# A change to a kernel

A Trainium2 kernel in Tile. Each change is traced through the code before it is run; then its result is given, and at the end why.

## The inputs

From the reference program:

~~~python
D_MODEL = 1024
BATCH = 1
SEQ = 1024
DEPTH = 1
CHUNK = 64
P_DIM = 256
SB_HEAD_DIM = 64
SB_WIDTH = 3 * D_MODEL // 8
SB_HEADS = SB_WIDTH // SB_HEAD_DIM
SB_QBLOCK = 128
ML_HEADS = 4
ML_WIDTH = 3 * D_MODEL // 8
ML_HEAD_DIM = ML_WIDTH // ML_HEADS
CONV_K = 4
SGU_WIDTH = D_MODEL - SB_WIDTH - ML_WIDTH
SGU_GROUPS = 4
SGU_GROUP_DIM = SGU_WIDTH // SGU_GROUPS
SGU_BLOCK = 128
IN_SPLITS = (SB_WIDTH, SB_WIDTH, SB_WIDTH, ML_WIDTH, ML_WIDTH, ML_WIDTH, ML_WIDTH, ML_HEADS, ML_HEADS, SGU_WIDTH, SGU_WIDTH)
N_IN = 3 * SB_WIDTH + 4 * ML_WIDTH + 2 * ML_HEADS + 2 * SGU_WIDTH
N_GROUPS = 4
EXPERTS_PER_GROUP = 8
N_EXPERTS = N_GROUPS * EXPERTS_PER_GROUP
TOP_K = 2
D_EXPERT = D_MODEL // 4
MOE_BLOCK = 512
EPS = 1e-6
kernel_name = "hymba_style_sb_mlstm_gmlp_hmoe_ple"
F32 = jnp.float32
~~~

The reference program's inputs, by name, type and shape:

~~~text
x: float32 [1, 1024, 1024]
p: float32 [1, 1, 1024, 256]
norm1_g: float32 [1, 1024]
w_in: float32 [1, 1024, 3208]
conv_w: float32 [1, 4, 768]
conv_b: float32 [1, 768]
igate_b: float32 [1, 4]
fgate_b: float32 [1, 4]
mnorm_g: float32 [1, 384]
sb_out_g: float32 [1, 384]
sgu_ln_g: float32 [1, 256]
sgu_ln_b: float32 [1, 256]
sgu_w: float32 [1, 4, 128, 128]
sgu_b: float32 [1, 4, 128]
sgu_out_g: float32 [1, 256]
w_out: float32 [1, 1024, 1024]
norm2_g: float32 [1, 1024]
router_gw: float32 [1, 1024, 4]
router_gb: float32 [1, 4]
router_ew: float32 [1, 1024, 32]
router_eb: float32 [1, 32]
w_gate: float32 [1, 32, 1024, 256]
w_up: float32 [1, 32, 1024, 256]
w_down: float32 [1, 32, 256, 1024]
ple_norm_g: float32 [1, 1024]
ple_gate_w: float32 [1, 1024, 1024]
ple_proj_w: float32 [1, 256, 1024]
final_g: float32 [1024]
~~~

## The kernel

This version passes the check below. Parts that the changes do not touch are left out, as marked.

~~~python
import math
from contextlib import ExitStack
import concourse.bass as bass
import concourse.tile as tile
from concourse import mybir
from concourse.bass import ds
from concourse.masks import make_identity
from concourse._compat import with_exitstack
F32 = mybir.dt.float32
F16 = mybir.dt.float16
I32 = mybir.dt.int32
AF = mybir.ActivationFunctionType
OP = mybir.AluOpType
AX = mybir.AxisListType
PSUM = bass.MemoryType.PSUM
DRAM = bass.MemoryType.DRAM
P = 128
S = 1024
D = 1024
NT = S // P
KT = D // P
EPS = 1e-6
SW = 64.0
ISW = 1.0 / SW
# ... lines 25 to 27 left out
HM = 4
# ... lines 29 to 31 left out
NG = 4
# ... lines 33 to 35 left out
NE = 32
EPG = 8
DE = 256
CAP = 128
BIG = 1 << 20
ZCLAMP = 40.0
NB = WM + 8
DEBUG=0
NWS2 = 4
# ... lines 45 to 54 stand in the diff
def hybrid_kernel(ctx, tc, x, p, norm1_g, w_in, conv_w, conv_b, igate_b, fgate_b, mnorm_g, sb_out_g,
                  sgu_ln_g, sgu_ln_b, sgu_w, sgu_b, sgu_out_g, w_out, norm2_g,
                  router_gw, router_gb, router_ew, router_eb, w_gate, w_up, w_down,
                  ple_norm_g, ple_gate_w, ple_proj_w, final_g, out, dbg=None, stop=99):
    nc = tc.nc
    dbg = dbg or {}
    def pool(c, name, bufs=1, side="left", space=None):
        kw = {"space": space} if space is not None else {"side": side, "reuse_waits": "tile"}
        return c.enter_context(tc.tile_pool(name=name, bufs=bufs, **kw))
    const = pool(ctx, "const")
    dram = pool(ctx, "dram", space=DRAM)
    ps = pool(ctx, "ps", 1, space=PSUM)
    small = pool(ctx, "small", 4)
    jk = const.tile([P, D], F16, name="jk")
    turn = {}
    def bank(which, name, dt=F32, n=512):
        i = turn.get(which, 0)
        turn[which] = i + 1
        b = which[i % len(which)]
        return ps.tile([P, n], dt, tag="b" + b, name=name)
    def tap(name, view, src):
        if name in dbg:
            nc.sync.dma_start(view(dbg[name]), src)
    def rows(src, n):
        return bass.AP(tensor=src.tensor, offset=src.offset, ap=[[0, P], [1, n]])
    def rsq(ms, n, cnt, name, tag):
        a = small.tile([P, n], F32, name=name + "a", tag=tag + "a")
        nc.vector.tensor_scalar(a, ms, 1.0 / cnt, EPS, op0=OP.mult, op1=OP.add)
        r = small.tile([P, n], F32, name=name + "r", tag=tag + "r")
        nc.gpsimd.tensor_tensor(r, a, nhalf[:, :n], op=OP.pow)
        return r
    def rnorm(src, n, name, tag):
        ms = small.tile([P, 1], F32, name=name, tag=tag + "m")
        nc.scalar.activation(jk[:, :n], src, AF.Square, accum_out=ms)
        return rsq(ms, 1, n, name, tag)
    def split(hi, lo, src, scale):
        nc.scalar.activation(hi, src, AF.Copy, scale=scale)
        nc.vector.scalar_tensor_tensor(lo, src, scale, hi, op0=OP.mult, op1=OP.subtract)
    def mm3(o, a, w, first, last):
        nc.tensor.matmul(o, a[0], w[0], start=first, stop=False)
        nc.tensor.matmul(o, a[0], w[1], start=False, stop=False)
        nc.tensor.matmul(o, a[1], w[0], start=False, stop=last)
    nc.scalar.preload_act_table_set("natural_log_exp_and_others")
    nhalf = const.tile([P, 8], F32, name="nhalf")
    nc.vector.memset(nhalf, -0.5)
    ident = const.tile([P, P], F32, name="ident")
    make_identity(nc, ident)
    identh = const.tile([P, P], F16, name="identh")
    nc.vector.tensor_copy(identh, ident)
    negm = const.tile([P, P], F16, name="negm")
    nc.vector.memset(negm, 0.0)
    nc.gpsimd.affine_select(negm, negm, pattern=[[-1, P]], compare_op=OP.is_gt, fill=-60000.0,
                            base=0, channel_multiplier=1)
    wmask = const.tile([P, P], F32, name="wmask")
    nc.vector.memset(wmask, 0.0)
    nc.gpsimd.affine_select(wmask, wmask, pattern=[[1, P]], compare_op=OP.is_ge, fill=-1e30,
                            base=0, channel_multiplier=-1)
    tri = const.tile([P, P], F16, name="tri")
    nc.vector.memset(tri, 1.0)
    nc.gpsimd.affine_select(tri, tri, pattern=[[1, P]], compare_op=OP.is_gt, fill=0.0,
                            base=0, channel_multiplier=-1)
    ones = const.tile([P, P], F16, name="ones")
    nc.vector.memset(ones, 1.0)
# ... lines 118 to 125 stand in the diff
    zyc = dram.tile([S, WU], F32, name="zyc")
    mxd = dram.tile([NT * HM, P], F32, name="mxd")
# ... lines 128 to 134 stand in the diff
    def view(off, shape, dt):
        n = math.prod(shape[1:]) * (1 if dt == F16 else 2)
        v = arena[:, off // 2:off // 2 + n]
        if dt != F16:
            v = v.bitcast(dt)
        if len(shape) == 3:
            v = v.rearrange("p (a b) -> p a b", b=shape[2])
        if len(shape) == 4:
            v = v.rearrange("p (a b c) -> p a b c", b=shape[2], c=shape[3])
        return v
    class Slots:
        def __init__(self, **tags):
            self.tags, self.n = tags, dict.fromkeys(tags, 0)
        def tile(self, shape, dt, tag, name=None, bufs=None):
            offs = self.tags[tag]
            self.n[tag] += 1
            return view(offs[(self.n[tag] - 1) % len(offs)], shape, dt)
    hTh = view(0, [P, KT, S], F16)
    hTl = view(16384, [P, KT, S], F16)
# ... lines 154 to 158 left out
        for _ in range(n):
            nc.tensor.matmul(pz[:, :P], tri, ones, start=True, stop=True)
    def load_w(name, cols, tag="wst"):
# ... lines 162 to 164 left out
        parts = []
        def fetch():
            k0 = 2 * len(parts)
            if k0 == KT:
                return
            st = wp.tile([P, 2, NB], F32, tag)
# ... lines 171 to 176 left out
        for _ in wp.tags[tag]:
            fetch()
        return wh, wl, parts, fetch
    def split_w(W):
        def lo(h, l, st):
            nc.vector.scalar_tensor_tensor(l, st, SW, h, op0=OP.mult, op1=OP.subtract)
            W[3]()
        for n in range(KT // 2):
            if n:
                lo(*W[2][n - 1])
            h, l, st = W[2][n]
# ... lines 188 to 190 left out
    def proj(name, m, n, ops, halves=True):
# ... lines 192 to 199 left out
        sl = slice(half * 512, half * 512 + 512)
        return proj(name, m, 512, lambda k: ([w[:, k, c0:c0 + m] for w in W[:2]], (hTh[:, k, sl], hTl[:, k, sl])))
    def projN(name, W, n, t, halves=True):
        sl = slice(t * P, t * P + P)
# ... lines 204 to 217 left out
    at = pool(cA, "at", 2, "right")
# ... lines 219 to 223 left out
        sl = slice(half * 512, half * 512 + 512)
# ... lines 225 to 254 left out
        def load(t):
            xs[t] = xp.tile([P, D], F32, name=f"x{t}", tag="x")
            nc.sync.dma_start(xs[t], x[0, t * P:(t + 1) * P, :])
        def root(t):
            rs[t] = rnorm(xs[t], D, f"r1_{t}", "n1")
        def norm(t):
            nc.vector.scalar_tensor_tensor(xs[t], xs[t], rs[t], g1, op0=OP.mult, op1=OP.mult)
# ... lines 262 to 348 left out
        st = u2.tile([P, NG, 6], F32, name=f"st{i}", tag="st")
# ... lines 350 to 389 left out
        live = []
# ... lines 391 to 405 left out
        nc.scalar.activation(zr, zr, AF.Exp, scale=-1.0)
# ... lines 407 to 446 left out
        nc.scalar.activation(sg, sg, AF.Exp, scale=-1.0)
# ... lines 448 to 456 left out
        R = NT * HM
# ... lines 458 to 466 left out
        pt = bank("012", "grt")
# ... lines 468 to 482 left out
        pt = bank("012", "gre")
# ... lines 484 to 486 left out
        be = mi[:, HM + R:2 * R + HM]
# ... lines 488 to 492 left out
        pt = bank("012", "grm")
# ... lines 494 to 504 left out
        nc.scalar.activation(e3, m0, AF.Exp, scale=-1.0, bias=gb[:, 2:3])
        yield
        pt = bank("012", "grc")
# ... lines 508 to 513 left out
        def fetch(k):
            st = wp.tile([P, D], F32, "wo")
            nc.sync.dma_start(st, w_out[0, k * P:(k + 1) * P, :])
            return st
        live = [fetch(0), fetch(1)]
# ... lines 519 to 524 left out
        def __init__(self, h, i):
            self.h, self.i, self.n = h, i, (i + 1) * P
# ... lines 527 to 588 left out
        def norm(self):
            i = self.i
            r = rnorm(ya[:, i], WA, f"ra{i}", "na")
            yield
            nc.vector.scalar_tensor_tensor(ya[:, i], ya[:, i], r, gy[:, 0:WA], op0=OP.mult, op1=OP.mult)
            tap("y", lambda d: d[i * P:(i + 1) * P, 0:WA], ya[:, i])
    bc = lambda a, n: a.unsqueeze(2).to_broadcast([P, HM, n])
    v97 = lambda a: a[:, :HM * 97].rearrange("p (h d) -> p h d", d=97)
    class Rows:
        def __init__(self, c):
            self.c, self.sl, self.early, self.po = c, slice(c * P, c * P + P), c < 2, {}
        def tile(self, shape, tag, bufs=1):
            if self.early:
                return wp.tile(shape, F32, tag)
            return m3.tile(shape, F32, name=f"{tag}{self.c}", tag=tag, bufs=bufs)
        def bank(self, which, name):
            return bank("012" if self.early else which, name)
# ... lines 606 to 716 left out
        def out_mm(self, nh, j0=0, j1=KT):
# ... lines 718 to 722 left out
        def residual(self, nh):
# ... lines 724 to 726 left out
            ns = slice(nh * 512, nh * 512 + 512)
# ... lines 728 to 738 left out
        def normed(self):
            t = self.c
            nc.vector.scalar_tensor_tensor(self.xt, self.h2, self.r, g2, op0=OP.mult, op1=OP.mult)
            self.hl = o2.tile([P, 2, D], F16, name=f"hl{t}", tag="hl")
# ... lines 743 to 749 left out
        def hidden(self):
            t = self.c
            self.hT = o2.tile([P, 2, KT, P], F16, name=f"h2T{t}", tag="h2T", bufs=1)
            for a in range(2):
                pt = bank("67", f"h2t{t}{a}", F16, 1024)
                for k in range(KT):
                    nc.tensor.transpose(pt[:, k * P:(k + 1) * P], self.hl[:, a, k * P:(k + 1) * P], identh)
                (nc.vector.tensor_copy if a and t < NT - 1 else nc.scalar.copy)(self.hT[:, a], pt.rearrange("p (k t) -> p k t", t=P))
# ... lines 758 to 764 left out
        def route(self):
            t = self.c
            ls = small.tile([P, 36], F32, name=f"ls{t}", tag="ls")
            nc.vector.tensor_reduce(ls, self.pr.rearrange("p a n -> p n a"), axis=AX.X, op=OP.add)
            lt = small.tile([P, 36], F32, name=f"lt{t}", tag="lt")
            nc.vector.scalar_tensor_tensor(lt, ls, ISW, rb, op0=OP.mult, op1=OP.add)
            tap("lg", lambda d: d[self.sl, :], lt)
            sm = self.sm = lambda n, name, dt=F32: small.tile([P, n], dt, name=f"{name}{t}", tag=name)
            gl = lt[:, 0:4]
            gm = sm(1, "gm")
            nc.vector.tensor_reduce(gm, gl, axis=AX.X, op=OP.max)
            eq = sm(4, "eq")
            nc.vector.scalar_tensor_tensor(eq, gl, gm, wi, op0=OP.is_equal, op1=OP.mult)
            top = sm(1, "top")
            nc.vector.tensor_reduce(top, eq, axis=AX.X, op=OP.max)
            nc.vector.tensor_scalar(eq, eq, top, -1e30, op0=OP.is_lt, op1=OP.mult)
            self.lt, self.gm, self.eq = lt, gm, eq
        def choose(self):
            t, sm, lt, eq = self.c, self.sm, self.lt, self.eq
            el = lt[:, 4:36]
            em = sm(NE, "em")
            nc.vector.tensor_tensor(em.rearrange("p (g e) -> p g e", e=EPG), el.rearrange("p (g e) -> p g e", e=EPG),
                                    eq.unsqueeze(2).to_broadcast([P, 4, EPG]), op=OP.add)
            mx = sm(8, "mx")
# ... lines 789 to 799 stand in the diff
        def weights(self):
            t, sm, mx = self.c, self.sm, self.mx
            gx = sm(4, "gx")
            nc.vector.tensor_scalar(gx, self.lt[:, 0:4], self.gm, None, op0=OP.subtract)
            gs = sm(1, "gs")
            nc.scalar.activation(gx, gx, AF.Exp, accum_out=gs)
            dx = sm(1, "dx")
            nc.vector.tensor_tensor(dx, mx[:, 1:2], mx[:, 0:1], op=OP.subtract)
            nc.scalar.activation(dx, dx, AF.Exp)
            dn = sm(1, "den")
            nc.vector.scalar_tensor_tensor(dn, dx, 1.0, gs, op0=OP.add, op1=OP.mult)
            nc.vector.reciprocal(dn, dn)
            nc.vector.tensor_scalar(vf32[:, t, 0, 2:3], dn, ISW, None, op0=OP.mult)
            nc.vector.scalar_tensor_tensor(vf32[:, t, 1, 2:3], dx, ISW, dn, op0=OP.mult, op1=OP.mult)
        def slots(self, which="4"):
            t, sm = self.c, self.sm
            before = T[t - 1] if t else None
            both = bank(which, f"ppos{t}")
            pp_ = both[:, :NE]
            nc.tensor.matmul(pp_, tri, self.Mh, start=True, stop=False)
            nc.tensor.matmul(pp_, ones, Macc, start=False, stop=True)
            if before:
                before.count(both[:, NE:NE + 2])
            at = sm(2, "at")
# ... lines 824 to 827 left out
            slot = sm(NE, "slot")
# ... lines 829 to 838 left out
        def send(self):
# ... lines 840 to 843 left out
            for k in range(2):
                nc.gpsimd.tensor_copy(si[:, k:k + 1], sf[:, k:k + 1])
                s_ = nc.gpsimd.indirect_dma_start(
# ... lines 847 to 851 left out
    def projections():
# ... lines 853 to 860 left out
        W = load_w(*jobs[0][:2])
        for _ in split_w(W):
# ... lines 863 to 891 left out
        done = 0
# ... lines 893 to 948 left out
    ready = [view(o, [P, 2 * D], F32) for o in (0, 8192, 16384, 24576, 32768)]
    gpool = Slots(gh=(40960, 49152), gl=(57344, 65536))
    m3 = pool(cM, "m3", 1)
    cO = ExitStack()
    o2 = pool(cO, "o2", 2, "right")
    lo = pool(cO, "lo", 1, "right")
    o3 = pool(cO, "o3", 2, "right")
    g2 = lo.tile([P, D], F32, name="g2")
    wr = lo.tile([P, KT, 2, 36], F16, name="wr")
    rb = lo.tile([P, 36], F32, name="rb")
    T[0].load_x()
    T[1].load_x()
    nc.gpsimd.dma_start(g2, rows(norm2_g, D))
    wrs = view(65536, [P, KT, 36], F32)
    nc.sync.dma_start(wrs[:, :, 0:4], router_gw[0].rearrange("(k q) n -> q k n", q=P))
    nc.sync.dma_start(wrs[:, :, 4:36], router_ew[0].rearrange("(k q) n -> q k n", q=P))
    split(wr[:, :, 0], wr[:, :, 1], wrs, SW)
    nc.gpsimd.dma_start(rb[:, 0:4], rows(router_gb, 4))
    nc.gpsimd.dma_start(rb[:, 4:36], rows(router_eb, 32))
    fill = view(69632, [P, NE * S // P // 4, 4], I32)
    nc.gpsimd.memset(fill, 0)
# ... lines 970 to 975 stand in the diff
    nc.gpsimd.iota(ei, pattern=[[1, NE]], base=0, channel_multiplier=0, allow_small_or_imprecise_dtypes=True)
# ... lines 977 to 983 stand in the diff
    nc.gpsimd.iota(places, pattern=[[1, P]], base=-S, channel_multiplier=0, allow_small_or_imprecise_dtypes=True)
    marked = lo.tile([P, 2, 2, P], F16, name="marked")
    seen = lo.tile([P, 2], F32, name="seen")
    nc.vector.memset(seen, 0.0)
    tok = lo.tile([P, NT], F16, name="tok")
    nc.gpsimd.iota(tok, pattern=[[P, NT]], base=0, channel_multiplier=1, allow_small_or_imprecise_dtypes=True)
# ... lines 990 to 995 stand in the diff
        def __init__(self, e, w, g, wx=None, tb=None, xg=None):
            self.e, self.w, self.g, self.wx, self.tb, self.xg = e, w, g, wx, tb, xg
            self.st, self.slot, self.xT = [None] * 3, [None] * 3, None
            self.ids = head[:, e:e + 1] if e in (0, 1) else None
        def fetch(self, slot, a, q=nc.sync):
            self.slot[a] = slot
            self.st[a] = slot.rearrange("p (k n) -> p k n", k=KT if a < 2 else 2)
            q.dma_start(self.st[a], self.w[a].rearrange("(k q) n -> q k n", q=P))
        def free(self, a, now=True):
            if now and self.e != "o":
                ready.append(self.slot[a])
        def split_g(self, a, half=None):
            if a == 0 and not half:
                self.gw = [self.g.tile([P, KT, 2 * DE], F16, name=f"g{p_}{self.e}", tag=f"g{p_}") for p_ in "hl"]
            cs = slice(a * DE, (a + 1) * DE)
            ks = slice(0, KT) if half is None else slice(half * 4, half * 4 + 4)
            split(self.gw[0][:, ks, cs], self.gw[1][:, ks, cs], self.st[a][:, ks], SW)
            self.free(a, half != 0)
        def split_d(self):
            if self.e == "o":
                self.dw = [self.g.tile([P, KT, 2 * DE], F16, name=f"d{p_}o", tag=f"g{p_}").rearrange("p k n -> p (k n)")
                           [:, :2 * D].rearrange("p (k n) -> p k n", k=2) for p_ in "hl"]
# ... lines 1018 to 1020 left out
                self.dw = [self.wx.tile([P, 2, D], F16, name=f"d{p_}{self.e}", tag=f"d{p_}", bufs=NDW) for p_ in "hl"]
            split(self.dw[0], self.dw[1], self.st[2], SW)
            self.free(2)
        def gather(self):
            if self.ids is None:
                self.ids = self.tb[:, 0:1]
            nc.gpsimd.indirect_dma_start(
                out=self.xg.rearrange("p a k n -> p (a k n)"), out_offset=None, in_=hn2s,
                in_offset=bass.IndirectOffsetOnAxis(ap=self.ids, axis=0),
                bounds_check=S - 1, oob_is_err=False)
        def room(self):
            return self.wx.tile([P, 2, KT, P], F16, name=f"xT{self.e}", tag="xT", bufs=1)
        def turned(self):
            self.xT = self.xT or self.room()
            for a in range(2):
                pt = bank("01", f"xt{self.e}{a}", F16, 1024)
                for k in range(KT):
                    nc.tensor.transpose(pt[:, k * P:(k + 1) * P], self.xg[:, a, k], identh)
                (nc.vector.tensor_copy if a else nc.scalar.copy)(self.xT[:, a], pt.rearrange("p (k t) -> p k t", t=P))
        def up(self, a=None):
            if not a:
                self.pg = bank("23", f"pg{self.e}")
            cs = slice(0, 2 * DE) if a is None else slice(a * DE, a * DE + DE)
            for k in range(KT):
                mm3(self.pg[:, cs], (self.xT[:, 0, k], self.xT[:, 1, k]), (self.gw[0][:, k, cs], self.gw[1][:, k, cs]),
                    k == 0, k == KT - 1)
        def act(self):
            sg_ = self.wx.tile([P, DE], F32, name=f"sgl{self.e}", tag="sgl", bufs=1)
            nc.scalar.activation(sg_, self.pg[:, :DE], AF.Silu, scale=ISW)
            self.hm = self.wx.tile([P, DE], F32, name=f"hm{self.e}", tag="hm")
            nc.vector.scalar_tensor_tensor(self.hm, self.pg[:, DE:], ISW, sg_, op0=OP.mult, op1=OP.mult)
        def hidden(self):
            ph = bank("4", f"ph{self.e}")
            for k in range(2):
                nc.tensor.transpose(ph[:, k * P:(k + 1) * P], self.hm[:, k * P:(k + 1) * P], ident)
            self.hT = self.wx.tile([P, 2, 2, P], F16, name=f"hT{self.e}", tag="hT")
            split(self.hT[:, 0], self.hT[:, 1], ph[:, :2 * P].rearrange("p (k t) -> p k t", t=P), 1.0)
        def down(self):
            self.pd = []
            for nh in range(2):
                ns = slice(nh * 512, nh * 512 + 512)
                pd = bank("56", f"pd{self.e}{nh}")
# ... lines 1063 to 1065 left out
                self.pd.append(pd)
        def scaled(self):
            self.yo = self.wx.tile([P, D], F32, name=f"yo{self.e}", tag="yo", bufs=1 if self.e == "o" else NYO)
            for nh, pd in enumerate(self.pd):
                nc.scalar.activation(self.yo[:, nh * 512:nh * 512 + 512], pd, AF.Copy, scale=self.tb.bitcast(F32)[:, 2:3])
        def scatter(self):
            s_ = nc.gpsimd.indirect_dma_start(
                out=ys, out_offset=bass.IndirectOffsetOnAxis(ap=self.tb[:, 1:2], axis=0),
                in_=self.yo, in_offset=None, bounds_check=2 * S - 1, oob_is_err=False)
            if self.e != "o":
                for o in ysc:
                    tc.declare_no_dep(s_.ins, o.ins, reason="distinct rows")
                ysc.append(s_)
        def run(self):
            for a in range(2):
                self.fetch(self.wx.tile([P, 2 * D], F32, name="wst", tag="wst"), a)
                self.split_g(a)
            self.gather()
            for f in (self.turned, self.up, self.act, self.hidden):
                f()
            self.fetch(self.wx.tile([P, 2 * D], F32, name="wst", tag="wst"), 2)
            for f in (self.split_d, self.down, self.scaled, self.scatter):
# ... lines 1088 to 1093 stand in the diff
            parts += [(e + 2, 0), (e + 2, 1)]
        if e:
# ... lines 1096 to 1101 stand in the diff
            E[e].fetch(ready.pop(0), a, q)
    feed(len(ready))
    def at_(c, f, *a):
        if 0 <= c < NT:
            getattr(T[c], f)(*a)
    with tc.manual_schedule(engines=FOUR):
        T[0].turned()
        T[2].decay()
# ... lines 1110 to 1115 stand in the diff
            at_(s - 3, "normed")
            at_(s - 3, "parted")
            if s > 2:
                at_(s - 1, "load_x")
            at_(s, "reads")
            at_(s - 4, "hidden")
            at_(s - 2, "residual", 0)
            at_(s - 2, "out_mm", 1)
            at_(s - 5, "weights")
            at_(s, "scale")
            for i in HALVES.get(s, ()):
                E[i // 4].split_g(i % 4 // 2, i % 2)
# ... lines 1128 to 1160 left out
        nc.gpsimd.dma_start(h2s[T[n].sl, :], T[n].h2)
        T[n - 1].choose()
        T[n].hidden()
# ... lines 1164 to 1168 left out
        last = bank("2", "last")[:, 0:2]
        T[n].count(last)
        nc.vector.tensor_tensor(head, seen, last, op=OP.add)
        cO.close()
        cM.close()
        cR.close()
        fg, g3 = yaf[:, 0:D], yaf[:, D:2 * D]
        ws3 = pool(ctx, "ws3")
        kept, spare = [], [ws3.tile([P, 2 * D], F32, name=f"ws3{i}") for i in range(3)]
# ... lines 1178 to 1197 stand in the diff
        assert NX == 3
        spare[3:3] = [ws2.tile([P, 2 * D], F32, name=f"ws2{i}") for i in range(NWS2)]
        ready[0:0] = spare[:EARLY]
        feed(EARLY)
        for e in range(2):
            E[e].xg = xgs[e]
        E[0].gather()
        E[1].gather()
        ready[0:0] = spare[EARLY:]
        feed(len(spare) - EARLY, nc.gpsimd)
        for t in (n - 2, n - 1, n):
            T[t].weights()
            T[t].send()
        counts()
# ... lines 1212 to 1224 stand in the diff
                        more.tb = ovc.tile([P, 4], I32, name="tbo")
# ... lines 1226 to 1447 stand in the diff
        'ple_norm_g', 'ple_gate_w', 'ple_proj_w', 'final_g']
_OUTS = [((1, 1024, 1024), 'float32')]
def kernel(**inputs):
    import numpy as _np
    import concourse.bacc as _bacc
    import concourse.tile as _tile
    from concourse import mybir as _mybir
    from concourse.bass_utils import run_bass_kernel_spmd as _run
    nc = _bacc.Bacc("TRN2", target_bir_lowering=False, num_devices=1)
    arrays, args = {}, []
    for name in _INS:
        a = _np.ascontiguousarray(inputs[name])
        arrays[f"in_{name}_dram"] = a
        args.append(nc.dram_tensor(f"in_{name}_dram", a.shape, _mybir.dt.from_np(a.dtype), kind="ExternalInput").ap())
    for i, (shape, dtype) in enumerate(_OUTS):
        dt = _mybir.dt.from_np(_np.dtype(dtype))
        args.append(nc.dram_tensor(f"out_{i}_dram", shape, dt, kind="ExternalOutput").ap())
# ... lines 1465 to 1469 left out
~~~

## The check

Each version is built for the chip and then run in the instruction-level simulator with its race detector on. The run must end, and the outputs must be finite and agree with the reference within bounds. A version can fail by a data race, a semaphore race, a deadlock, NaN or inf, wrong values, a read of memory that it has not written, or a refusal by the build. The simulator fills memory that was never written with NaN and refuses most reads of bytes that still belong to an earlier tile. Tile gives a tile its slot at its first write; tiles of one tag take their slots in the order in which the code first writes them, while other ready work may be reordered; a deadlock over slots is found when the kernel is built. The race detector takes semaphore waits and drains, with what follows from them, as order. Queue order serves between TensorE's matmuls and transposes, except in the row-tile case below; on another engine it does not order a compute instruction's write after an earlier compute instruction's read, whatever the distance. It also counts as data races, when nothing orders them, two engines on one PSUM bank and 32-partition quadrant, reads included; two matmuls from different row tiles of one tiling mode into one bank and quadrant; and two Pool instructions in which different Q7 cores both read or both write the same 16 partitions, the cores being counted from each operand's start partition. A wait on an engine's compute instruction covers its earlier compute instructions. Most reads of SBUF or PSUM bytes last written under another tensor's name are refused, padding included.

## Change 1, to the kernel above

~~~diff
--- before.py
+++ after.py
@@ -45,10 +45,37 @@
 NWS3 = 4
 EARLY = 7
 NX = 3
-SEQ = 30
+SEQ = 31
 NDW = 2
-NYO = 3
-KEEP = lambda e: min(8, max(0, (e - 2) // 4))
+NYO = 2
+GW = {7: (0, 1), 8: (2, 3), 9: (4,)}
+GLAG = 1
+RANK = 4
+SETS = (9, 30)
+TILES = ((11, 13), (14, 16), (17, 19), (21, 23), (25, 27))
+AFTER = (9, 12, 14, 19, 23, 28, 30)
+from collections import defaultdict
+_p = defaultdict(list)
+def add(k, *ops): _p[k] += ops
+for t, (L, C) in enumerate(TILES):
+    add((L, "turned"), ("load", t))
+    add((L + 1, "hidden"), ("add", t), ("embed", t))
+    add((L + 1, "gate"), ("norm", t))
+    add((C, "up"), ("turned", t))
+    for i in range(2):
+        add((C + i, "mm"), ("mm", t, i))
+        add((C + i, "gate"), ("gate", t, i), ("square", t, i))
+    add((C + 2, "up"), ("out", t))
+add((30, "turned"), ("load", 5))
+add((31, "up"), ("embed", 5), ("add", 5))
+add((31, "turned"), ("norm", 5), ("turned", 5), ("mm", 5, 0, "7", "23"))
+add((31, "hidden"), ("load", 6, 1), ("gate", 5, 0), ("square", 5, 0))
+add((NE, 0), ("mm", 5, 1, "4", "23"), ("load", 7, 0, 0), ("embed", 6), ("add", 6), ("norm", 6), ("gate", 5, 1), ("square", 5, 1))
+add((NE, 1), ("turned", 6), ("out", 5), ("mm", 6, 0, "7", "23"), ("embed", 7), ("add", 7), ("gate", 6, 0), ("square", 6, 0), ("norm", 7))
+add((NE, 2), ("mm", 6, 1, "4", "23"), ("turned", 7), ("gate", 6, 1), ("square", 6, 1))
+add((NE, 3), ("mm", 7, 0, "7", "23"), ("out", 6), ("gate", 7, 0), ("square", 7, 0), ("mm", 7, 1, "4", "23"), ("gate", 7, 1), ("square", 7, 1), ("out", 7))
+PLAN = dict(_p)
+KEEP = lambda e: min(8, max(0, e - 2))
 HALVES = {3: (0,), 4: (1,), 5: (2,), 6: (3,), 7: (4, 5), 8: (6, 7)}
 FOUR = {mybir.EngineType.PE, mybir.EngineType.Activation, mybir.EngineType.DVE, mybir.EngineType.Pool}
 @with_exitstack
@@ -118,8 +145,9 @@
     one1 = const.tile([P, 1], F32, name="one1")
     nc.vector.memset(one1, 1.0)
     COLS = const.tile([P, 4, NT, HM], F32, name="COLS")
-    gates = const.tile([P, 2, NT, HM], F32, name="gates")
-    vec = const.tile([P, 64], F32, name="vec")
+    gv = const.tile([P, 2, 64], F32, name="gv")
+    gates = gv[:, 0].rearrange("p (q t h) -> p q t h", q=2, h=HM)
+    vec = gv[:, 1]
     zqk = dram.tile([2 * WM, S], F32, name="zqk")
     zvb = dram.tile([S, HM * (DM + 1)], F32, name="zvb")
     zob = dram.tile([S, WM], F32, name="zob")
@@ -128,7 +156,7 @@
     dcd = dram.tile([NT * HM, 1], F32, name="dcd")
     hn2s = dram.tile([S, 2 * D], F16, name="hn2s")
     h2s = dram.tile([S, D], F32, name="h2s")
-    pps = dram.tile([S, D], F32, name="pps")
+    perm = dram.tile([S, 4], I32, name="perm")
     tab = dram.tile([S * NE, 4], I32, name="tab")
     ys = dram.tile([2 * S, D], F32, name="ys")
     arena = pool(ctx, "arena").tile([P, 36 * S], F16, name="arena")
@@ -789,11 +817,14 @@
             nc.vector.max(mx, em)
             ix = sm(8, "ix", mybir.dt.uint32)
             nc.vector.max_index(ix, mx, em)
-            xf = sm(2, "xf")
-            nc.vector.tensor_copy(xf, ix[:, 0:2])
+            xf = sm(3, "xf")
+            nc.vector.tensor_copy(xf[:, 0:2], ix[:, 0:2])
             self.M = [sm(NE, "M1"), sm(NE, "M2")]
             for k in range(2):
                 nc.vector.tensor_scalar(self.M[k], ei, xf[:, k:k + 1], None, op0=OP.is_equal)
+            key = xf[:, 2:3]
+            nc.vector.tensor_reduce(key, xf[:, 0:2], axis=AX.X, op=OP.max)
+            nc.vector.tensor_scalar(LE[:, t], ei, key, None, op0=OP.is_ge)
             self.Mh = sm(NE, "Mh", F16)
             nc.vector.tensor_tensor(self.Mh, self.M[0], self.M[1], op=OP.add)
             self.mx = mx
@@ -970,6 +1001,10 @@
     nc.gpsimd.memset(fill[:, :, 0:2], BIG)
     for a in range(4):
         nc.gpsimd.dma_start(tab.rearrange("(a q r) c -> a q r c", q=P, a=4)[a], fill)
+    zero = view(70656, [P, 512], F32)
+    nc.gpsimd.memset(zero, 0.0)
+    def clear(a):
+        nc.sync.dma_start(ys.rearrange("(a q) (b n) -> a q b n", q=P, b=2)[a], zero.unsqueeze(1).to_broadcast([P, 2, 512]))
     wi = lo.tile([P, 4], F32, name="wi")
     nc.gpsimd.iota(wi, pattern=[[-1, 4]], base=4, channel_multiplier=0, allow_small_or_imprecise_dtypes=True)
     ei = lo.tile([P, NE], F32, name="ei")
@@ -977,7 +1012,7 @@
     vals = const.tile([P, NT, 2, 4], I32, name="vals")
     for k in range(2):
         nc.gpsimd.iota(vals[:, :, k, 0], pattern=[[P, NT]], base=0, channel_multiplier=1)
-        nc.gpsimd.iota(vals[:, :, k, 1], pattern=[[P, NT]], base=k * S, channel_multiplier=1)
+        nc.gpsimd.iota(vals[:, :, k, 1], pattern=[[2 * P, NT]], base=k, channel_multiplier=2)
     nc.gpsimd.memset(vals[:, :, :, 3:4], 0)
     vf32 = vals.bitcast(F32)
     places = lo.tile([P, P], F16, name="places")
@@ -990,6 +1025,7 @@
     head = const.tile([P, 2], I32, name="head")
     Macc = const.tile([P, NE], F16, name="Macc")
     nc.vector.memset(Macc, 0.0)
+    LE = gv.bitcast(F16).rearrange("p a (t e) -> p (a t) e", e=NE)
     sc = []
     ysc = []
     class Expert:
@@ -1088,6 +1124,19 @@
                 f()
     E = [Expert(e, (w_gate[0, e], w_up[0, e], w_down[0, e]), gpool) for e in range(NE)]
     yaf = ya.rearrange("p t n -> p (t n)")
+    class GateW:
+        def __init__(self):
+            self.st, self.slot = [None] * 5, [None] * 5
+        def fetch(self, slot, a, q=nc.sync):
+            self.slot[a] = slot
+            k = KT if a < 4 else 2
+            src = ple_gate_w[0][:, a * DE:(a + 1) * DE] if a < 4 else ple_proj_w[0]
+            self.st[a] = slot.rearrange("p (k n) -> p k n", k=k)
+            q.dma_start(self.st[a], src.rearrange("(k q) n -> q k n", q=P))
+        def split(self, a, hi, lo):
+            split(hi, lo, self.st[a], SW)
+            ready.append(self.slot[a])
+    E.append(GateW())
     parts = [(0, 0), (0, 1), (1, 0), (1, 1), (0, 2)]
     for e in range(NE):
         if e + 2 <= SEQ:
@@ -1096,6 +1145,7 @@
             parts += [(e, 2)]
         if SEQ <= e < NE - 1:
             parts += [(e + 1, 0), (e + 1, 1)]
+        parts += [(NE, a) for a in GW.get(e, ())]
     def feed(n, q=nc.sync):
         for _ in range(n):
             e, a = parts.pop(0)
@@ -1110,6 +1160,8 @@
         T[2].load_y()
         for s in range(2, NT + 1):
             at_(s, "scores")
+            for a in range(4 * s - 8, min(4 * s - 4, 2 * NT)):
+                clear(a)
             at_(s - 1, "turned")
             at_(s + 1, "load_y")
             at_(s - 2, "out_mm", 0)
@@ -1178,20 +1230,29 @@
         if NWS3 > 3:
             spare.append(pool(ctx, "ws4").tile([P, 2 * D], F32, name="ws4"))
         ws2 = pool(ctx, "ws2", 1, "right")
-        c5 = ExitStack()
         xgp = pool(ctx, "xgp", 1, "right")
         tabs = xgp.tile([P, NE, 4], I32, name="tabs")
-        cnt = xgp.tile([1, NE], F32, name="cnt")
+        cnt = xgp.tile([1, 2, NE], F32, name="cnt")
         mxi = xgp.tile([1, 1], I32, name="mxi")
         cnti = xgp.tile([1, NE], I32, name="cnti")
         mxc = xgp.tile([1, 1], F32, name="mxc")
+        done = xgp.tile([P, NE + 1], F32, name="done")
+        order = xgp.tile([P, NT, 4], I32, name="order")
+        nc.gpsimd.memset(cnt, 0.0)
+        nc.gpsimd.memset(done[:, 0:1], 0.0)
+        for t in range(NT - 1):
+            nc.gpsimd.memset(cnt[:, 1, AFTER[t]:AFTER[t] + 1], float(S * P * (t + 1)))
         def counts():
-            pcn = bank("2", "pcn")[:, :NE]
-            nc.tensor.matmul(pcn, ones, Macc, start=True, stop=True)
-            nc.vector.tensor_copy(cnt, pcn[0:1])
-            nc.vector.tensor_reduce(mxc, cnt, axis=AX.X, op=OP.max)
-            nc.vector.tensor_copy(cnti, cnt)
+            pcn = bank("2", "pcn")[:, :2 * NE]
+            nc.tensor.matmul(pcn[:, :NE], ones, Macc, start=True, stop=True)
+            for t in range(NT):
+                nc.tensor.matmul(pcn[:, NE:], ones, LE[:, t], start=(t == 0), stop=(t == NT - 1))
+            nc.vector.tensor_copy(cnt[:, 0], pcn[0:1, :NE])
+            nc.vector.scalar_tensor_tensor(cnt[:, 1], pcn[0:1, NE:], float(-S), cnt[:, 1], op0=OP.mult, op1=OP.add)
+            nc.vector.tensor_reduce(mxc, cnt, axis=AX.XY, op=OP.max)
             nc.vector.tensor_copy(mxi, mxc)
+            nc.vector.tensor_copy(cnti, cnt[:, 0])
+            nc.vector.tensor_copy(done[:, 1:], pcn[:, NE:])
             nc.gpsimd.dma_start(tabs, tab[0:P * NE].rearrange("(q e) c -> q e c", e=NE))
         xgs = [xgp.tile([P, 2, KT, P], F16, name=f"xg{i}") for i in range(NX - 1)]
         xgs.append(yaf[:, 2 * D:].bitcast(F16).rearrange("p (a k n) -> p a k n", a=2, k=KT))
@@ -1212,13 +1273,19 @@
     def at_e(e, f, *a):
         if 0 <= e < NE:
             getattr(E[e], f)(*a)
-    over = nc.values_load(mxi, min_val=0, max_val=S)
+    over = nc.values_load(mxi, min_val=0, max_val=S * S)
     with tc.If(over > CAP):
         with tc.tile_pool(name="ovc", bufs=1, side="right") as ovc:
+            late = ovc.tile([1, 1], F32, name="late")
+            nc.vector.tensor_reduce(late, cnt[:, 1], axis=AX.X, op=OP.max)
+            least = ovc.tile([1, S // CAP], I32, name="least")
+            nc.gpsimd.iota(least, pattern=[[CAP, S // CAP]], base=0, channel_multiplier=0)
+            nc.vector.tensor_scalar(least[:, 0:1], late, 0.0, float(S), op0=OP.is_le, op1=OP.mult)
             with tc.For_i(0, NE) as e:
-                with tc.For_i(1, S // CAP) as b:
+                with tc.For_i(0, S // CAP) as b:
                     n_e = nc.values_load(cnti[:, ds(e, 1)], min_val=0, max_val=S)
-                    with tc.If(n_e > b * CAP):
+                    n_b = nc.values_load(least[:, ds(b, 1)], min_val=0, max_val=S)
+                    with tc.If(n_e > n_b):
                         sq = lambda w: w[0, ds(e, 1)].rearrange("o k n -> (o k) n")
                         more = Expert("o", (sq(w_gate), sq(w_up), sq(w_down)), ovc, ovc, None, xgs[-1])
                         more.xT = more.room()
@@ -1226,222 +1293,186 @@
                         nc.gpsimd.dma_start(more.tb, tab.rearrange("(b q e) c -> b q e c", q=CAP, e=NE)
                                             [ds(b, 1), :, ds(e, 1), :].rearrange("b q e c -> q (b e c)"))
                         more.run()
-    wx = pool(c5, "wx", 2, "right")
+    wx = pool(ctx, "wx", 2, "right")
     for e in range(NE):
         E[e].tb, E[e].xg, E[e].wx = tabs[:, e], xgs[e % NX], wx
     def refill(e):
-        while len(kept) < KEEP(e) and ready:
+        while retired[0] < KEEP(e) and ready:
+            retired[0] += 1
             kept.append(ready.pop(0))
         feed(min(len(ready), len(parts)))
+    retired = [0]
     def slot():
         return (kept or ready).pop(0)
-    h3s = []
-    def load_h3(t, q=nc.sync):
-        h3 = ((hp, pin, pws)[t // 2] if t < 6 else Y[1]).rearrange("p (t n) -> p t n", t=2)[:, t % 2]
-        q.dma_start(h3, h2s[t * P:(t + 1) * P, :])
-        h3s.append(h3)
-    pg_ = []
-    def gate_w(nh, n, *parts):
-        if n == 0 and "h" in parts:
-            pg_.append([gpool.tile([P, KT, 2 * DE], F16, name=f"pg{a}{nh}", tag=f"g{a}") for a in "hl"])
-        hi, lo = (w[:, :, n * DE:(n + 1) * DE] for w in pg_[nh])
-        if "h" in parts:
-            nc.scalar.activation(hi, pst[2 * nh + n].rearrange("p (k n) -> p k n", k=KT), AF.Copy, scale=SW)
-        if "l" in parts:
-            nc.vector.scalar_tensor_tensor(lo, pst[2 * nh + n].rearrange("p (k n) -> p k n", k=KT), SW, hi, op0=OP.mult, op1=OP.subtract)
-    ptr = {}
-    def embed_t(g):
-        ptr[g] = bank("27", f"ptr{g}")
-        for i in range(4):
-            nc.tensor.transpose(ptr[g][:, i * P:(i + 1) * P], pin[:, (4 * g + i) * P:(4 * g + i + 1) * P], ident)
-    def embed_split(g):
-        pt = ptr[g].rearrange("p (t k n) -> p t k n", t=2, k=2)
-        split(pT[:, 2 * g:2 * g + 2, 0], pT[:, 2 * g:2 * g + 2, 1], pt, 1.0)
+    def ranks():
+        R.s = slot()
+        f = R.s.bitcast(F16).rearrange("p (a t e) -> p a t e", a=8, e=NE)
+        R.own, R.acc = f[:, 0, :NT], f[:, 1, :NT]
+        nc.vector.tensor_copy(R.own[:, :, 0:1], LE[:, :, 0:1])
+        nc.vector.tensor_tensor(R.own[:, :, 1:], LE[:, :, 1:], LE[:, :, :-1], op=OP.subtract)
+        nc.gpsimd.memset(R.acc[:, 0], 0.0)
+        for t in range(1, NT):
+            nc.gpsimd.tensor_tensor(R.acc[:, t], R.acc[:, t - 1], R.own[:, t - 1], op=OP.add)
+    def ranked():
+        pk = bank("7", "rank")[:, :NT * NE]
+        nc.tensor.matmul(pk, tri, R.own.rearrange("p t e -> p (t e)"), start=True, stop=False)
+        nc.tensor.matmul(pk, ones, R.acc.rearrange("p t e -> p (t e)"), start=False, stop=True)
+        w = R.s[:, D:D + NT * NE].rearrange("p (t e) -> p t e", e=NE)
+        nc.vector.tensor_tensor(w, pk.rearrange("p (t e) -> p t e", e=NE),
+                                done[:, :NE].unsqueeze(1).to_broadcast([P, NT, NE]), op=OP.add)
+        nc.vector.tensor_tensor(w, w, R.own, op=OP.mult)
+        R.at = R.s[:, D + NT * NE:D + NT * NE + NT]
+        nc.vector.tensor_reduce(R.at, w, axis=AX.X, op=OP.add)
+        R.pos = R.s.bitcast(I32)[:, 3 * D // 2:3 * D // 2 + NT]
+    def reorder():
+        sent = []
+        for t in range(NT):
+            nc.gpsimd.tensor_copy(R.pos[:, t:t + 1], R.at[:, t:t + 1])
+            s_ = nc.gpsimd.indirect_dma_start(
+                out=perm, out_offset=bass.IndirectOffsetOnAxis(ap=R.pos[:, t:t + 1], axis=0), in_=vals[:, t, 0, :], in_offset=None)
+            for o in sent:
+                tc.declare_no_dep(s_.ins, o.ins, reason="distinct rows")
+            sent.append(s_)
+        kept.append(R.s)
+        nc.gpsimd.dma_start(order, perm.rearrange("(t q) c -> q t c", q=P))
+    class R:
+        pass
+    W = E[NE]
+    def gate_w(a):
+        nh, n = a // 2, a % 2
+        if n == 0:
+            pg_.append([slot().bitcast(F16).rearrange("p (k n) -> p k n", k=KT) for _ in "hl"])
+        W.split(a, *(w[:, :, n * DE:(n + 1) * DE] for w in pg_[nh]))
+    def proj_w():
+        pw.append(slot().bitcast(F16).rearrange("p (a k n) -> p a k n", a=2, k=2))
+        W.split(4, pw[0][:, 0], pw[0][:, 1])
+    pg_, pw, sets = [], [], []
+    def new_set():
+        a, b, c = (slot() for _ in range(3))
+        sets.append(((a[:, :D], a[:, D:]), b, c[:, :D].bitcast(F16).rearrange("p (a k t) -> p a k t", a=2, k=KT), c[:, D:]))
+    outs = []
     class Gate:
         def __init__(self, t):
-            self.t, self.sl = t, slice(t * P, t * P + P)
-        def embed_mm(self, nh):
-            ns = slice(nh * 512, nh * 512 + 512)
-            if nh == 0:
-                self.pq = pqs[self.t % 5]
-            pd = bank("47", f"ppd{self.t}{nh}")
-            for k in range(2):
-                mm3(pd, (pT[:, self.t, 0, k], pT[:, self.t, 1, k]), (pw[:, 0, k, ns], pw[:, 1, k, ns]), k == 0, k == 1)
-            nc.scalar.activation(self.pq[:, ns], pd, AF.Copy, scale=ISW)
-        def load(self, q=nc.sync):
-            t = self.t
-            if t > 1:
-                load_h3(t, nc.gpsimd)
-            self.h3 = h3s[t]
-            self.y0 = (Y + pst + Y[:1])[t].rearrange("p (k n) -> p k n", k=2)
-            q.dma_start(self.y0, ys.rearrange("(k s) n -> s k n", k=2)[self.sl])
+            self.t = t
+        def rows(self, out, src):
+            nc.gpsimd.indirect_dma_start(out=out, out_offset=None, in_=src,
+                                         in_offset=bass.IndirectOffsetOnAxis(ap=order[:, self.t, 0:1], axis=0),
+                                         bounds_check=S - 1, oob_is_err=False)
+        def load(self, s=0, n=None):
+            assert len(ysc) > (AFTER + (NE - 1,))[self.t]
+            h, self.y0, self.hT, self.gt = sets[s]
+            self.h3 = h[self.t % 2 if n is None else n]
+            self.pin = wx.tile([P, 2 * P], F32, name=f"pin{self.t}", tag="pin", bufs=1)
+            self.rows(self.h3, h2s)
+            self.rows(self.pin, p[0, 0])
+            self.rows(self.y0, ys.rearrange("(s k) n -> s (k n)", k=2))
         def add(self):
             for a in range(2):
-                nc.vector.tensor_tensor(self.h3, self.h3, self.y0[:, a], op=OP.add)
-            tap("h3", lambda d: d[self.sl, :], self.h3)
-            self.r = rnorm(self.h3, D, f"rg{self.t}", "n3")
+                nc.vector.tensor_tensor(self.h3, self.h3, self.y0[:, a * D:(a + 1) * D], op=OP.add)
+            ms = small.tile([P, 1], F32, name=f"ms{self.t}", tag="ms")
+            nc.scalar.activation(jk, self.h3, AF.Square, accum_out=ms)
+            self.r = rsq(ms, 1, D, f"rg{self.t}", "n3")
         def norm(self):
-            self.hn = g5.tile([P, D], F32, name=f"hn{self.t}", tag="hn")
+            self.hn = self.y0[:, :D]
             nc.vector.scalar_tensor_tensor(self.hn, self.h3, self.r, g3, op0=OP.mult, op1=OP.mult)
+        def embed(self):
+            pt = bank("01", f"ptr{self.t}")[:, :2 * P]
+            for k in range(2):
+                nc.tensor.transpose(pt[:, k * P:(k + 1) * P], self.pin[:, k * P:(k + 1) * P], ident)
+            self.pT = wx.tile([P, 2, 2, P], F16, name=f"pT{self.t}", tag="pT")
+            split(self.pT[:, 0], self.pT[:, 1], pt.rearrange("p (k t) -> p k t", k=2), 1.0)
         def turned(self):
-            t = self.t
-            self.hT = g5.tile([P, 2, KT, P], F16, name=f"h3T{t}", tag="h3T")
             for k0 in range(0, KT, 4):
-                pt = bank("01", f"h3t{t}{k0}")
+                pt = bank("01", f"h3t{self.t}{k0}")
                 for k in range(4):
                     nc.tensor.transpose(pt[:, k * P:(k + 1) * P], self.hn[:, (k0 + k) * P:(k0 + k + 1) * P], ident)
                 split(self.hT[:, 0, k0:k0 + 4], self.hT[:, 1, k0:k0 + 4], pt.rearrange("p (k t) -> p k t", t=P), 1.0)
-        def mm(self, nh):
-            if nh == 0:
-                self.gt = g5.tile([P, D], F32, name=f"gt{self.t}", tag="gt")
-            self.pg = bank("2356", f"pgt{self.t}{nh}")
+        def mm(self, nh, be="4", bg="7"):
+            ns = slice(nh * 512, nh * 512 + 512)
+            self.pd = bank(be, f"ppd{self.t}{nh}")
+            for k in range(2):
+                mm3(self.pd, (self.pT[:, 0, k], self.pT[:, 1, k]), (pw[0][:, 0, k, ns], pw[0][:, 1, k, ns]), k == 0, k == 1)
+            self.pg = bank(bg, f"pgt{self.t}{nh}")
             for k in range(KT):
                 mm3(self.pg, (self.hT[:, 0, k], self.hT[:, 1, k]), (pg_[nh][0][:, k], pg_[nh][1][:, k]), k == 0, k == KT - 1)
         def gate(self, nh):
             ns = slice(nh * 512, nh * 512 + 512)
             nc.scalar.activation(self.gt[:, ns], self.pg, AF.Tanh, scale=0.5 * ISW)
-            nc.vector.scalar_tensor_tensor(self.gt[:, ns], self.gt[:, ns], 1.0, self.pq[:, ns], op0=OP.add, op1=OP.mult)
-            nc.vector.scalar_tensor_tensor(self.h3[:, ns], self.gt[:, ns], 0.5, self.h3[:, ns], op0=OP.mult, op1=OP.add)
+            nc.vector.scalar_tensor_tensor(self.gt[:, ns], self.gt[:, ns], 1.0, self.pd, op0=OP.add, op1=OP.mult)
+            nc.vector.scalar_tensor_tensor(self.h3[:, ns], self.gt[:, ns], 0.5 * ISW, self.h3[:, ns], op0=OP.mult, op1=OP.add)
         def square(self, nh):
             if nh == 0:
                 self.sq = small.tile([P, 2], F32, name=f"sq{self.t}", tag="sq")
             nc.scalar.activation(jk[:, :512], self.h3[:, nh * 512:nh * 512 + 512], AF.Square,
                                  accum_out=self.sq[:, nh:nh + 1])
         def out(self):
-            if self.t < NT - 1:
-                r = rnorm(self.h3, D, f"rf{self.t}", "n4")
-                nc.vector.scalar_tensor_tensor(self.gt, self.h3, r, fg, op0=OP.mult, op1=OP.mult)
-                nc.sync.dma_start(out[0, self.sl, :], self.gt)
-                return
-            self.square(1)
             nc.vector.tensor_tensor(self.sq[:, 0:1], self.sq[:, 0:1], self.sq[:, 1:2], op=OP.add)
             r = rsq(self.sq[:, 0:1], 1, D, f"rf{self.t}", "n4")
-            for nh in range(2):
-                ns = slice(nh * 512, nh * 512 + 512)
-                nc.vector.scalar_tensor_tensor(self.gt[:, ns], self.h3[:, ns], r, fg[:, ns], op0=OP.mult, op1=OP.mult)
-                (nc.scalar if nh else nc.sync).dma_start(out[0, self.sl, ns], self.gt[:, ns])
+            nc.vector.scalar_tensor_tensor(self.h3, self.h3, r, fg, op0=OP.mult, op1=OP.mult)
+            s_ = nc.gpsimd.indirect_dma_start(
+                out=out[0], out_offset=bass.IndirectOffsetOnAxis(ap=order[:, self.t, 0:1], axis=0), in_=self.h3, in_offset=None)
+            for o in outs:
+                tc.declare_no_dep(s_.ins, o.ins, reason="distinct rows")
+            outs.append(s_)
     G = [Gate(t) for t in range(NT)]
-    def at_g(t, f, *a):
-        if 0 <= t < NT:
+    def plan(e, point):
+        for f, t, *a in PLAN.get((e, point), ()):
             getattr(G[t], f)(*a)
-    def load_pg(q, n):
-        q.dma_start(pst[n].rearrange("p (k n) -> p k n", k=KT),
-                    ple_gate_w[0][:, n * DE:(n + 1) * DE].rearrange("(k q) n -> q k n", q=P))
     with tc.manual_schedule(engines=FOUR):
         nc.scalar.activation(jk[:, :1], vf32[:, n, 1, 2:3], AF.Silu)
         E[0].turned()
         E[2].gather()
         E[0].split_d()
-        for e in range(SEQ):
+        for e in range(NE):
             refill(e)
-            at_e(e - 2, "scatter")
+            if e <= SEQ:
+                at_e(e - 2, "scatter")
             at_e(e + NX, "gather")
+            if e == RANK:
+                ranks()
+            if e == RANK + 1:
+                reorder()
+                nc.gpsimd.dma_start(fg, rows(final_g, D))
+                nc.gpsimd.dma_start(g3, rows(ple_norm_g, D))
             E[e].up()
+            plan(e, "up")
+            if e >= SEQ:
+                at_e(e - 1, "down")
+                E[e].split_d()
             E[e].act()
-            E[e + 1].turned()
+            if e >= SEQ:
+                at_e(e - 1, "scaled")
+                at_e(e - 1, "scatter")
+            at_e(e + 1, "turned")
+            plan(e, "turned")
             E[e].hidden()
+            plan(e, "hidden")
+            if e == RANK:
+                ranked()
             if e + 2 <= SEQ:
                 E[e + 2].split_g(0)
                 E[e + 2].split_g(1)
-            at_e(e - 1, "down")
-            if e:
-                E[e].split_d()
-            at_e(e - 1, "scaled")
-        for e in range(SEQ, NE):
-            refill(e)
-            if e == SEQ:
-                E[e - 2].scatter()
-            at_e(e + NX, "gather")
-            if e == NE - 2:
-                pin, pws, hp, *pst = [slot() for _ in range(7)]
-                nc.gpsimd.dma_start(pin.rearrange("p (t n) -> p t n", t=NT), p[0, 0].rearrange("(t q) n -> q t n", q=P))
-                nc.gpsimd.dma_start(pws.rearrange("p (k n) -> p k n", k=2),
-                                    ple_proj_w[0].rearrange("(k q) n -> q k n", q=P))
-            if e == NE - 1:
-                load_h3(0, nc.gpsimd)
-                nc.gpsimd.dma_start(g3, rows(ple_norm_g, D))
-                load_pg(nc.gpsimd, 0)
-            if e == SEQ:
-                E[e].up()
-                E[e - 1].down()
-            else:
-                E[e].up(0)
-                E[e].up(1)
-            E[e].split_d()
-            E[e].act()
-            if e == SEQ:
-                E[e - 1].scaled()
-                E[e - 1].scatter()
-            at_e(e + 1, "turned")
-            E[e].hidden()
-            at_e(e + 1, "split_g", 0)
-            if e == NE - 1:
-                pw = slot().bitcast(F16).rearrange("p (a k n) -> p a k n", a=2, k=2)
-                pT = slot().bitcast(F16).rearrange("p (t a k n) -> p t a k n", t=NT, a=2, k=2)
-                embed_t(0)
-                embed_t(1)
-                split(pw[:, 0], pw[:, 1], pws.rearrange("p (k n) -> p k n", k=2), SW)
-            E[e].down()
-            E[e].scaled()
-            E[e].scatter()
-            at_e(e + 1, "split_g", 1)
-        Y = [slot() for _ in range(3)]
-        load_pg(nc.gpsimd, 1)
-        G[0].load(nc.gpsimd)
-        load_pg(nc.gpsimd, 2)
-        load_pg(nc.gpsimd, 3)
-        load_h3(1, nc.gpsimd)
-        G[1].load(nc.gpsimd)
-        for g in range(4):
-            if g > 1:
-                embed_t(g)
-            embed_split(g)
-        G[2].load(nc.gpsimd)
-        c5.close()
-        pqp = pool(ctx, "pqp", 1, "right")
-        pqs = [xg.rearrange("p a k n -> p (a k n)").bitcast(F32) for xg in xgs[:-1]][:5]
-        pqs += [pqp.tile([P, D], F32, name=f"pq{n}") for n in range(5 - len(pqs))]
-        g5 = pool(ctx, "g5", 2, "right")
-        gate_w(0, 0, "h", "l")
-        G[0].embed_mm(0)
-        G[0].embed_mm(1)
-        gate_w(0, 1, "h", "l")
-        G[1].embed_mm(0)
-        G[1].embed_mm(1)
-        G[2].embed_mm(0)
-        G[0].add()
-        G[2].embed_mm(1)
-        G[3].embed_mm(0)
-        G[3].embed_mm(1)
-        G[0].norm()
-        G[4].embed_mm(0)
-        G[0].turned()
-        gate_w(1, 0, "h", "l")
-        gate_w(1, 1, "h", "l")
-        G[4].embed_mm(1)
-        G[1].add()
-        G[1].norm()
-        nc.gpsimd.dma_start(fg, rows(final_g, D))
-        for t in range(NT + 1):
-            at_g(t + 3, "load")
-            at_g(t - 1, "gate", 1)
-            at_g(t, "mm", 0)
-            at_g(t - 1, "out")
-            if t:
-                at_g(t + 4, "embed_mm", 0)
-            if t:
-                at_g(t + 2, "add")
-                at_g(t + 1, "turned")
-            at_g(t, "gate", 0)
-            if t == NT - 1:
-                G[t].square(0)
-            at_g(t, "mm", 1)
-            if t:
-                at_g(t + 4, "embed_mm", 1)
-            else:
-                G[1].turned()
-                G[2].add()
-            at_g(t + 2, "norm")
+            elif e < NE - 1:
+                E[e + 1].split_g(0)
+                E[e + 1].split_g(1)
+            if e < SEQ:
+                plan(e, "mm")
+                at_e(e - 1, "down")
+                if e:
+                    E[e].split_d()
+                for a in GW.get(e - GLAG, ()):
+                    gate_w(a) if a < 4 else proj_w()
+                if e in SETS:
+                    new_set()
+                plan(e, "gate")
+                at_e(e - 1, "scaled")
+            plan(e, "end")
+        plan(NE, "pre")
+        E[NE - 1].down()
+        E[NE - 1].scaled()
+        E[NE - 1].scatter()
+        for n in range(20):
+            plan(NE, n)
 _INS = ['x', 'p', 'norm1_g', 'w_in', 'conv_w', 'conv_b', 'igate_b', 'fgate_b', 'mnorm_g', 'sb_out_g',
         'sgu_ln_g', 'sgu_ln_b', 'sgu_w', 'sgu_b', 'sgu_out_g', 'w_out', 'norm2_g',
         'router_gw', 'router_gb', 'router_ew', 'router_eb', 'w_gate', 'w_up', 'w_down',
~~~

### Trace

1. The hunks, in order.
   - Constants: `SEQ = 31`, `NYO = 2`, a `PLAN` of gate work inside the expert loop, and `KEEP(e) = min(8, e - 2)`.
   - `gates` and `vec` become halves of `gv`.
   - `pps` goes and `perm` comes.
   - `choose` adds `key` and `LE[:, t]`.
   - `zero` and `clear(a)` zero `ys`; the second column of `vals` becomes 2*token+k.
   - `LE` is an F16 view of `gv`.
   - `GateW` becomes `E[32]`, and `GW` adds its parts.
   - `clear` calls go into the `s` loop.
   - `xgp` gains `done`, `order` and a wider `cnt`; `counts` uses bank 2.
   - The overflow branch gains `late` and `least`, and block 0.
   - The tail is rewritten with `ranks`, `ranked`, `reorder`, slot sets and a new `Gate`.

2. `gv` holds 2*64 fp32, which is 2*128 F16. With `e=32` each half gives 4 tiles, so `LE` is [P, 8, 32]. Does `LE[:, t]` destroy a live gate or `vec` value? Both lie in one tile, so accesses are ordered. The readers of `vec` and `gates` are in omitted lines, so a late read of either remains unseen.

3. Arena: `fill` spans bytes 69632 to 70656 and `zero` spans 70656 to 72704, below 73728. The second `gl` slot (65536 to 73728) covers it. Its first writer is E[1] through `HALVES[7]`. Clears run at s=2 (0..3), s=3 (4..7), s=4 (8..11) and s=5 (12..15), all coded earlier on the same tensor, so the split waits for their reads. All 16 blocks of `ys` are zeroed before the first scatter.

4. `counts`: the first group fills columns 0..31. The second starts with `start=(t == 0)` in the same bank. The PSUM page of the Trainium skill says a first matmul clears bits over the bank, not data, and group one is complete, so its sums stay. `cnt[:, 1]` becomes 1024*(128(t+1) - done) at `AFTER[t]`, at most 917504, exact in fp32 and below `S * S`. The other columns start at the memset zero and end at or below zero. Any late token gives at least 1024 > CAP and opens the branch.

5. Branch: `least[0]` is S when nothing is late, and `n_e > 1024` is never true; otherwise it is 0 and every non-empty block 0 runs. Entries 1..7 are 128b. Every late row of `ys` is therefore written before the main loop. The main loop later rewrites the same values, ordered behind any gather by the `ys` dependency.

6. Ranking: `own` is one-hot at the key and `acc` sums earlier tiles, at most 7, exact in F16. `tri` counts earlier partitions, and `done[:, :NE]`, whose column 0 is memset, adds the smaller keys. The positions permute 0..1023, so all of `perm` is written. In R.s, F16 bytes 0..512 and 1024..1536, w at floats 1024..1279, at 1280..1287 and pos 1536..1543 do not overlap. The DVE add has one PSUM input.

7. Slots: 5 arena views plus 8 spares make 13. Before the loop, four halves-freed slots and 8 spares feed (2,0),(2,1),(3,0),(3,1),(1,2),(4,0),(4,1),(2,2),(5,0),(5,1),(3,2),(6,0); `E[0].split_d` leaves 1 ready.
   - e=0 feeds through (6,1); e=1 (4,2),(7,0); e=2 (7,1),(5,2),(8,0); e=3 keeps 1 and feeds (8,1),(6,2).
   - e=4 keeps 2, `ranks` takes one, feeds (9,0),(9,1). e=5 feeds (7,2),G0 and R.s returns, kept 3.
   - e=6 feeds G1,(10,0), kept 4. e=7 feeds (10,1),(8,2), kept 5. e=8 feeds G2,G3, kept 6; `gate_w(0)` takes 2.
   - e=9 feeds (11,0),(11,1),(9,2),G4, kept 5, then 2 for `gate_w(2)` and 3 for the set: kept 0.
   - e=10 retires the eighth, which `proj_w` takes, and feeds (12,0),(12,1),(10,2),(13,0).
   - From e=12 on, three are fed and three freed, down to (29,2),(30,2),(31,2) at e=29.
   Every split finds its `st` set.

8. At e=29, `e + 2 <= SEQ` splits E[31]. At e=30, `elif e < NE - 1` splits E[31] again. Does it read overwritten weights? `parts` is empty at e=30, so slots A and B still hold w_gate and w_up of 31. The new `gw` lands in E[30]'s weight slot, last read by `E[30].up()` earlier in that trip. The values are right. A and B are appended twice: `ready` is A, B, C, A, B, D. `new_set` at e=30 pops A, B, C, three distinct slots, and no later `slot()` call meets the duplicates. The duplicate is wasteful and harmless.

9. Load assertions: at e=11 ten scatters exist, above 9; 13 above 12 at e=14; 16 above 14; 20 above 19; 24 above 23; 29 above 28 at e=30. Load 6 comes after scatter 30, so 31 > 30. Load 7 has 32 > 31.

10. Set reuse: tile 1 loads at e=14 after `turned` 0 read `y0` at 13. Tile 2 takes h[0] at 17 after `out` 0 at 15. Tile 7 takes set 0, h[0], after `out` 4 at 29, and `y0` after `turned` 5. `turned` 7 follows `mm(5, 1)`, the last reader of that hT.

11. `pin` has one buffer, and `("load", 7, 0, 0)` stands before `("embed", 6)`. Is this a slot deadlock? Pool stops at pin7 until PE has transposed pin6. The pin6 gather is earlier on Pool. PE reaches that embed after `mm(5, 1)`, whose hT, pT and banks 4 and 2/3 depend only on earlier work; bank 0/1 is drained by earlier copies. The first later Pool need, `rsq` of `add` 6, comes after the embed. There is no cycle.

12. Banks: `pd` in 4 follows `hidden`'s split and is read at "gate" before the next `hidden`. Bank 7 is read by tanh in that same point. At 31, `mm(5, 0)` comes after `act` has read pg31, and its gate at "hidden" precedes the next 7. The tail alternates 7 and 4 with a gate between reuses. `down` alternates 5 and 6 with `scaled` between. No tile is overwritten before its reader in code order.

13. `yo` with 2 buffers: scatter e runs at e+2 and the slot is reused at e+3; at 31, `scaled(30)` takes 28's, sent at 30. Space: `wx` loses 4 KiB and gains 1 KiB for pin and 2 KiB for pT; `xgp` gains under 0.5 KiB.

14. Gate values: `pd` carries SW, cancelled by `0.5 * ISW`. Rows 2s and 2s+1 of `ys` match the new `vals`. `out` scatters distinct rows and covers all 1024.

15. Weighing: no fault has been found. The riskiest new access is the second split of E[31] with its duplicated slots, closed by the empty `parts` at e=30 and the pop order A, B, C. Next is pin7 before pin6's read, closed by step 11. The unseen residue is the last reader of `vec` and `gates`, and how `declare_no_dep` keeps older scatters as dependencies of the interleaved `ys` gathers. The forecast is a pass.

Verdict before the run: it passes the check (chance of passing: 77 in 100).

### Result

The version passed the check.

## Why change 1 passed

A near version deadlocked:

~~~text
DeadlockException: Deadlock detected!
Tile ph31_10546 (needed by I-10547, InstMatmult from kernel.py::1087) is waiting for a slot of tag 'b4' of pool 'ps' (bufs=1); all of that tag's slots are held by ppd50_10514.
If the tiles on a line above must be live at the same time, raise bufs= for their tag or give some of them another tag.
  line 1490, in kernel: with _tile.TileContext(nc) as tc:
~~~

From that version to this one:

~~~diff
--- before.py
+++ after.py
@@ -69,10 +69,10 @@
 add((30, "turned"), ("load", 5))
 add((31, "up"), ("embed", 5), ("add", 5))
-add((31, "turned"), ("norm", 5), ("turned", 5), ("mm", 5, 0))
+add((31, "turned"), ("norm", 5), ("turned", 5), ("mm", 5, 0, "7", "23"))
 add((31, "hidden"), ("load", 6, 1), ("gate", 5, 0), ("square", 5, 0))
-add((NE, 0), ("mm", 5, 1, "4", "2"), ("load", 7, 0, 0), ("embed", 6), ("add", 6), ("norm", 6), ("gate", 5, 1), ("square", 5, 1))
-add((NE, 1), ("turned", 6), ("out", 5), ("mm", 6, 0, "4", "3"), ("embed", 7), ("add", 7), ("gate", 6, 0), ("square", 6, 0), ("norm", 7))
-add((NE, 2), ("mm", 6, 1, "7", "2"), ("turned", 7), ("gate", 6, 1), ("square", 6, 1))
-add((NE, 3), ("mm", 7, 0, "4", "3"), ("out", 6), ("gate", 7, 0), ("square", 7, 0), ("mm", 7, 1, "7", "2"), ("gate", 7, 1), ("square", 7, 1), ("out", 7))
+add((NE, 0), ("mm", 5, 1, "4", "23"), ("load", 7, 0, 0), ("embed", 6), ("add", 6), ("norm", 6), ("gate", 5, 1), ("square", 5, 1))
+add((NE, 1), ("turned", 6), ("out", 5), ("mm", 6, 0, "7", "23"), ("embed", 7), ("add", 7), ("gate", 6, 0), ("square", 6, 0), ("norm", 7))
+add((NE, 2), ("mm", 6, 1, "4", "23"), ("turned", 7), ("gate", 6, 1), ("square", 6, 1))
+add((NE, 3), ("mm", 7, 0, "7", "23"), ("out", 6), ("gate", 7, 0), ("square", 7, 0), ("mm", 7, 1, "4", "23"), ("gate", 7, 1), ("square", 7, 1), ("out", 7))
 PLAN = dict(_p)
 KEEP = lambda e: min(8, max(0, e - 2))
@@ -1002,4 +1002,8 @@
     for a in range(4):
         nc.gpsimd.dma_start(tab.rearrange("(a q r) c -> a q r c", q=P, a=4)[a], fill)
+    zero = view(70656, [P, 512], F32)
+    nc.gpsimd.memset(zero, 0.0)
+    def clear(a):
+        nc.sync.dma_start(ys.rearrange("(a q) (b n) -> a q b n", q=P, b=2)[a], zero.unsqueeze(1).to_broadcast([P, 2, 512]))
     wi = lo.tile([P, 4], F32, name="wi")
     nc.gpsimd.iota(wi, pattern=[[-1, 4]], base=4, channel_multiplier=0, allow_small_or_imprecise_dtypes=True)
@@ -1157,4 +1161,6 @@
         for s in range(2, NT + 1):
             at_(s, "scores")
+            for a in range(4 * s - 8, min(4 * s - 4, 2 * NT)):
+                clear(a)
             at_(s - 1, "turned")
             at_(s + 1, "load_y")
~~~

The tightest place is bank 4 in trip 31. There `plan(e, "turned")` issues `("mm", 5, 0, ...)` before `E[e].hidden()`, while its reader `("gate", 5, 0)` stands at `(31, "hidden")`, after it.

The near version used the defaults `be="4", bg="7"`, so `ppd50` held the single slot of tag `b4`. The message shows `ph31` waiting for that slot. Its holder is released only after `gate` reads `self.pd` on the Vector engine. That read comes after `hidden`'s `split`, which needs the transposes into `ph31`. Under `tc.manual_schedule(engines=FOUR)` this closes a cycle. The message names the tiles; the engine-order half is read from the code.

`("mm", 5, 0, "7", "23")` puts `ppd50` in bank 7. Its previous tile, `pg` of tile 4, was read in trip 28. `pgt50` goes to the bank of "23" that `pg31` does not hold. Bank 4 is free for `ph31`: `gate(4, 1)` read its last `pd` in trip 28. In the tail `pd` alternates 4, 7, 4, 7, 4, with each gate before the bank's reuse.

The deciding rule, one live tile per bank tag because `ps` has `bufs=1`, comes from the code and the message.

On a chip. No chip run of this version is shown, and a pass in the simulator leaves that open.

The trace in hindsight. The forecast was right. Step 12 decided it: it has the gate of `mm(5, 0)` precede the next use of bank 7, and each `pd` in bank 4 read before the next `hidden`. It never says that at 31 `pd` is live across `hidden`, which is why bank 4 had to be avoided there, and step 15 ranks other accesses as riskiest. Recounted and agreeing: the slot trips, the scatter counts 10, 13, 16, 20, 24, 29, 31, 32, the arena offsets and 917504. The pass settles, for the simulator, the duplicated slots of step 8 and the `pin` wait of step 11. Steps 2 and 15 leave the readers of `vec` and `gates` to left-out lines.

To carry over. When work is interleaved into a loop at fixed points, check every PSUM tile that stays live across an existing stage: with one slot per bank tag and a manual order, the stage must not need that bank when the tile's reader stands behind work that depends on the stage.
